# A change to a kernel

A Trainium2 kernel in raw Bass. Each change is traced through the code before it is run; then its result is given, and at the end why.

## The inputs

From the reference program:

~~~python
D_MODEL = 1024
BATCH = 1
SEQ = 1024
DEPTH = 1
DEC_BATCH = 8
DEC_SEQ = 1
PAST_LEN = 1024
PAGE_SIZE = 128
N_META = 16
BLOCK = 128
FOX_HEADS = 8
FOX_DH = 64
FOX_W = FOX_HEADS * FOX_DH
GLA_HEADS = 4
GLA_DK = 64
GLA_DV = 128
GLA_K = GLA_HEADS * GLA_DK
GLA_V = GLA_HEADS * GLA_DV
GLA_RANK = 16
GLA_TAU = 16.0
D_FF = ((-(-8 * D_MODEL // 3) + 255) // 256) * 256
LN_EPS = 1e-5
NORM_EPS = 1e-6
NEG_INF = -1e30
ALPHA = (2.0 * DEPTH) ** 0.25
BETA = (8.0 * DEPTH) ** -0.25
IN_SPLITS = (FOX_W, FOX_W, FOX_W, FOX_HEADS, GLA_K, GLA_K, GLA_V, GLA_V, GLA_RANK, D_MODEL, D_MODEL)
N_IN = sum(IN_SPLITS)
kernel_name = 'fox_gla_hybrid_step'
_drawn_inputs = setup_inputs
def setup_inputs(seed: int = 0) -> dict:
    key = jax.random.key(seed)
    ks = jax.random.split(key, 24)
    n_pages = PAST_LEN // PAGE_SIZE
    n_used = DEC_BATCH * n_pages
    n_pool = n_used + max(1, n_used // 4)
    nrm = lambda k, shape, s: jax.random.normal(k, shape, jnp.float32) * s
    page_table = jax.random.permutation(ks[5], n_pool)[:n_used].reshape(DEC_BATCH, n_pages).astype(jnp.int32)
    return {
        'x_prompt': nrm(ks[0], (BATCH, SEQ, D_MODEL), 1.0),
        'x_sample': nrm(ks[1], (DEC_BATCH, DEC_SEQ, D_MODEL), 1.0),
        'cache_k': nrm(ks[2], (DEPTH, n_pool, PAGE_SIZE, FOX_HEADS, FOX_DH), 1.0),
        'cache_v': nrm(ks[3], (DEPTH, n_pool, PAGE_SIZE, FOX_HEADS, FOX_DH), 1.0),
        'cache_lf': jax.nn.log_sigmoid(nrm(ks[4], (DEPTH, n_pool, PAGE_SIZE, FOX_HEADS), 1.0)),
        'state_gla': nrm(ks[6], (DEPTH, DEC_BATCH, GLA_HEADS, GLA_DK, GLA_DV), 1.0),
        'page_table': page_table,
        'meta': nrm(ks[7], (N_META, D_MODEL), 1.0),
        'w_in': nrm(ks[8], (DEPTH, D_MODEL, N_IN), D_MODEL ** -0.5),
        'b_f': nrm(ks[9], (DEPTH, FOX_HEADS), 0.1),
        'w_a2': nrm(ks[10], (DEPTH, GLA_RANK, GLA_K), GLA_RANK ** -0.5),
        'b_a': nrm(ks[11], (DEPTH, GLA_K), 0.1),
        'gla_norm_g': 1.0 + nrm(ks[12], (DEPTH, GLA_DV), 0.1),
        'w_pa': nrm(ks[13], (DEPTH, FOX_W, D_MODEL), FOX_W ** -0.5),
        'w_pb': nrm(ks[14], (DEPTH, GLA_V, D_MODEL), GLA_V ** -0.5),
        'w_o': nrm(ks[15], (DEPTH, D_MODEL, D_MODEL), D_MODEL ** -0.5 * BETA),
        'ln1_g': 1.0 + nrm(ks[16], (DEPTH, D_MODEL), 0.1),
        'ln1_b': nrm(ks[17], (DEPTH, D_MODEL), 0.05),
        'w_gate': nrm(ks[18], (DEPTH, D_MODEL, D_FF), D_MODEL ** -0.5),
        'w_up': nrm(ks[19], (DEPTH, D_MODEL, D_FF), D_MODEL ** -0.5),
        'w_down': nrm(ks[20], (DEPTH, D_FF, D_MODEL), D_FF ** -0.5 * BETA),
        'ln2_g': 1.0 + nrm(ks[21], (DEPTH, D_MODEL), 0.1),
        'ln2_b': nrm(ks[22], (DEPTH, D_MODEL), 0.05),
    }
def setup_inputs(seed=0):
    import zlib
    import numpy as np
    out = dict(_drawn_inputs(seed))
    spreads = {}
    factors = {'gla_norm_g': 3.72}
    for name, (base, spread) in spreads.items():
        noise = np.random.default_rng([zlib.crc32(name.encode()), seed]).standard_normal(out[name].shape)
        drawn = base * np.exp(spread * noise) if base else spread * noise
        out[name] = jnp.asarray(drawn.astype(out[name].dtype))
    for name, factor in factors.items():
        out[name] = (out[name] * factor).astype(out[name].dtype)
    return out
~~~

## The kernel

This version passes the check below. Parts that the changes do not touch are left out, as marked.

~~~python
from contextlib import ExitStack
import numpy as np
import concourse.bass as bass
from concourse import mybir
F32 = mybir.dt.float32
F32R = mybir.dt.float32r
BF16 = mybir.dt.bfloat16
I32 = mybir.dt.int32
ALU = mybir.AluOpType
ACT = mybir.ActivationFunctionType
AX = mybir.AxisListType.X
P = 128
D = 1024
KT = D // P
META, SEQ, NB = 16, 1024, 8
TP = META + SEQ
T = TP + NB
NT = 9
TAIL = TP - 8 * P
CHUNKS = [(0, 352), (352, 352), (704, 344)]
FH, DH = 8, 64
# ... lines 22 to 27 left out
PAGE, NPAGE = 128, 8
# ... lines 29 to 39 left out
RING = 3
# ... lines 41 to 48 left out
def width(t):
    return P if t < 8 else TAIL
SEG = 384
SEGS = -(-TP // SEG)
NI = 2 * NT
PER_SEG = SEG // P
GROUPS = 2 * SEGS
def probability_tiles():
    out = []
    for k in range(GROUPS):
        h, s = divmod(k, SEGS)
        q0, q1 = SEG * s, min(SEG * (s + 1), TP)
        n = -(-q1 // P)
        for t in range(n):
            c0 = max(q0, P * t)
            out.append((k, t, h, t, c0, q1 - c0, t == n - 1))
    return out
# ... lines 66 to 74 stand in the diff
    def loop(self, register, per):
        self.base, self.at, self.per = list(self.n), register, per
    def end(self, times):
        assert [a - b for a, b in zip(self.n, self.base)] == self.per, (self.n, self.base, self.per)
        self.n = [b + times * p for b, p in zip(self.base, self.per)]
        self.at, self.per = None, [0] * 8
    def before(self, b):
        return self.n[b] + (self.at * self.per[b] if self.at is not None and self.per[b] else 0)
    def after(self, b):
        return self.n[b] + 1 + (self.at * self.per[b] if self.at is not None and self.per[b] else 0)
# ... lines 85 to 92 stand in the diff
FFN_PER = [5, 5, 5, 5, 5, 5, 3, 3]
MEAN_BANKS, SQ_BANKS = [6, 7, 6], [7, 6, 7]
A3, B3 = [0, 1, 2], [3, 4, 5]
OUT_BANKS = [6, 7, 0, 1, 2, 3, 4, 5]
SILU = ACT.Silu
KV_STORES = 6
def build(nc, IN, OUT):
    es = ExitStack()
    with es:
        sems = {}
        def sem(name):
            if name not in sems:
                sems[name] = es.enter_context(nc.semaphore(name))
            return sems[name]
        bank_full = [sem(f"bank_full{b}") for b in range(8)]
        bank_free = [sem(f"bank_free{b}") for b in range(8)]
        raw_loaded = [sem(f"raw_loaded{s}") for s in range(RING)]
        psum = es.enter_context(nc.psum_tensor("psum", [P, 8, 512], F32))
# ... lines 111 to 118 left out
        def region(offset, limit):
            at = [offset]
# ... lines 121 to 130 left out
        identr = keep("identr", [P, P], F32R)
# ... lines 132 to 161 left out
        negc, lones = b("negc", [FH, TP]), b("lones", [FH, TP])
        a, b, c = at_a(), at_b(), at_c()
        alrT = c("alrT", [RANK, T])
        sq_tok, sk_tok, sv_tok = c("sq_tok", [NB, FW]), c("sk_tok", [NB, FW]), c("sv_tok", [NB, FW])
        svT = c("svT", [P, 4, NB])
        slf = c("slf", [NB, FH])
        C_AFTER = R1 + size([P, T], F32) + 3 * size([NB, FW], F32) + 128 + 32
# ... lines 169 to 175 stand in the diff
        lf_tok = c("lf_tok", [P, NT, FH])
        a, b, c = at_a(), at_b(), region(C_AFTER, RE - C_AFTER)
        kv = [a("kv0", [P, NPAGE, FW]), b("kv1", [P, NPAGE, FW]), c("kv2", [P, NPAGE, FW])]
        ss = c("ss", [P, NB, NPAGE, FH])
# ... lines 180 to 216 left out
        def f(ap):
            return ap.bitcast(F32)
        def apart(engine):
            engine.sem_inc(sem(f"apart_{str(engine.engine).split('.')[-1]}"), 1)
# ... lines 221 to 223 left out
        def _(sp):
            def small(dst, src):
                sp.dma_start(dst, src, allow_slow_non_contiguous=True).then_inc(sem("params_loaded"), 16)
            def halves(slot, parts):
                for dst, src in parts:
                    sp.dma_start(dst, src).then_inc(raw_loaded[slot], 16)
            def columns(slot, w, col):
                src = w.rearrange("(k p) n -> p k n", p=P)
                dst = raw[:, slot, :].rearrange("p (k n) -> p k n", n=P)
# ... lines 233 to 256 left out
            dst = raw[:, 0, :].rearrange("p (k n) -> p k n", n=P)
# ... lines 258 to 270 left out
            def spread(j):
                sp.dma_start(cb[:, :, :], negc_dram[bass.ds(2 * j, 2), :].partition_broadcast(P))\
                    .then_inc(sem("cb_loaded"), 16)
# ... lines 274 to 278 left out
            with sp.Fori(1, 4) as j:
# ... lines 280 to 282 left out
                sp.wait_ge(sem("scores_read"), NI * j)
# ... lines 284 to 288 left out
            def page(n, p):
                at = n * NPAGE + p
# ... lines 291 to 322 left out
            def merge_panels(m):
# ... lines 324 to 328 left out
                dst = raw[:, 0, :].rearrange("p (k n) -> p k n", n=P)
# ... lines 330 to 337 left out
            with sp.Fori(0, FGROUPS) as g:
# ... lines 339 to 341 left out
                for m in range(2):
                    panel_free(PAN_FFN + 6 * g + 4 + m)
                    slot = (4 + m) % RING
                    dst = raw[:, slot, :].rearrange("p (k n) -> p k n", k=2)
# ... lines 346 to 348 left out
        def _(pool):
# ... lines 350 to 374 left out
            pool.tensor_copy(identr[:, :], ident[:, :]).then_inc(made, 1)
# ... lines 376 to 380 left out
            def split(s, use, p):
# ... lines 382 to 384 left out
                apart(pool)
                pool.tensor_copy(wh[:, s, :], raw[:, s, :]).then_inc(sem("panel_high"), 1)
                pool.wait_ge(sem("panel_high"), p + 1)
                pool.tensor_tensor(wl[:, s, :], raw[:, s, :], f(wh[:, s, :]), ALU.subtract)\
# ... lines 389 to 395 left out
        def _(pe):
            B = Banks()
            mm = nc.tensor.matmul
            def take(b):
                if isinstance(B.before(b), int) and B.before(b) == 0:
                    return
                pe.wait_ge(bank_free[b], B.before(b))
            def give(b, ins):
                ins.then_inc(bank_full[b], 1)
# ... lines 405 to 411 stand in the diff
                    b = banks[c]
                    take(b)
                    if before_chunk is not None:
                        before_chunk(c)
                    out = psum[:, b, 0:cw]
                    for n, k in enumerate(ks):
                        w = (wt(wh, slot, k), wt(wl, slot, k))
                        x = [h[:, xs[1][n], c0:c0 + cw] for h in xs[0]]
                        first = mm(out, w[0], x[0], start=(n == 0), stop=False)
                        if release and c == 0 and n == 0:
# ... lines 422 to 428 stand in the diff
            for t in range(NT):
                rows = P if t < 8 else TAIL + NB
                pe.wait_ge(sem(f"x_loaded{t}"), 32 if t in (0, 8) else 16)
# ... lines 432 to 441 left out
            for b in range(8):
                settled(b)
            job(0, 0, A3, ALL8, X8, release=False)
            take(3)
            pe.wait_ge(sem("lf_ready"), 1)
            for t in range(NT):
                w = width(t)
# ... lines 449 to 454 left out
            for t in range(NT):
                w = width(t)
# ... lines 457 to 459 left out
            def turn(parts, banks, extra):
                def one(out, src, cols):
                    if len(src) == 1:
                        return nc.tensor.transpose(out, src[0][:, cols], ident[:, :])
                    mm(out, src[0][:, cols], identr[:, :], start=True, stop=False)
                    return mm(out, src[1][:, cols], identr[:, :], start=False, stop=True)
                for g, b in enumerate(banks):
                    take(b)
                    for t in range(4 * g, min(4 * g + 4, NT)):
                        w = width(t)
                        last = one(psum[0:w, b, (t - 4 * g) * P:(t - 4 * g + 1) * P], parts,
                                   slice(t * P, t * P + w))
                    if g == 2:
                        for m, e in enumerate(extra):
                            last = one(psum[0:NB, b, (m + 1) * P:(m + 2) * P], e, slice(TP, T))
                    give(b, last)
# ... lines 476 to 492 stand in the diff
                                  kh[rows, c0:c1], start=True, stop=(c1 != nk))
                    d0 = i * P - c0
# ... lines 495 to 503 stand in the diff
                    pe.wait_ge(sem("max_split"), GROUPS * j + k + 1)
                    for q in range(PER_SEG):
                        n = PER_SEG * k + q
# ... lines 507 to 520 stand in the diff
                        apart(pe)
                    out, off = psum[0:w, b, 0:n], c0 % SEG
                    keys, queries = slice(P * t, P * t + w), slice(c0, c0 + n)
                    mm(out, kh[rows, keys], qh[rows, queries], start=True, stop=False)
                    mm(out, kh[rows, keys], ql[rows, queries], start=False, stop=False)
                    mm(out, kl[rows, keys], qh[rows, queries], start=False, stop=False)
                    diagonal = c0 == P * t
                    last = mm(out, onesr[:, 0:w], nmT[:, k % 2, off:off + n], start=False, stop=not diagonal)
                    if diagonal:
                        m = min(P, n)
                        last = mm(psum[0:w, b, 0:m], identb[0:w, 0:w], early[0:w, 0:m], start=False,
                                  stop=True)
                    last.then_inc(sem("tile_full"), 1)
                def mix(x):
# ... lines 535 to 570 stand in the diff
                settled(6)
                last = mm(bank(b), ident[0:NB, n:n + 1].to_broadcast([NB, P]), sq_tok[:, :], start=True,
                          stop=True)
                give(b, last)
            take(2)
            pe.wait_ge(sem("dself_ready"), 1)
            last = mm(psum[:, 2, 0:64], ones[0:NB, :], dself[:, :, :].rearrange("a b h -> a (b h)"),
# ... lines 578 to 584 left out
            mm(bank(3), ones[:, :], flat(lfs), start=True, stop=False)
            mm(bank(3), low[:, :], flat(lfp), start=False, stop=False)
            last = mm(psum[:, 3, :].rearrange("q (b p h) -> q b p h", b=NB, p=NPAGE), ones[0:NB, :],
# ... lines 588 to 602 left out
            def sample_values(n):
# ... lines 604 to 621 left out
            with pe.Fori(0, 2) as i:
# ... lines 623 to 646 left out
                def within(c):
                    n, b = width(c), 2 * (c % 2)
                    cols = slice(c * P, c * P + n)
# ... lines 650 to 661 left out
                def outputs(c):
                    n, b = width(c), 4 + c % 2
                    take(b)
                    settled(2 * (c % 2))
                    if c > 0:
                        pe.wait_ge(sem("stp_ready"), 8 * i + c)
                    for h in range(2):
                        o = psum[:, b, h * P:h * P + n]
                        last = mm(o, vb_tok[0:n, c, h * P:(h + 1) * P], gsc[0:n, c % 2, h, 0:n], start=True,
                                  stop=(c == 0))
                        if c > 0:
                            last = mm(o, stp[:, c % 2, h, :], qe[:, c * P:c * P + n], start=False, stop=True)
                    give(b, last)
# ... lines 675 to 715 left out
            for m in range(KT):
                job(PAN_O + m, (PAN_O + m) % RING, (A3, B3)[m % 2], ALL8, ((oh, ol), ALL8),
                    before_chunk=(lambda c: pe.wait_ge(sem("mixed_split"), 2 * (c + 1))) if m == 0 else None)
# ... lines 719 to 734 left out
            with pe.Fori(0, FGROUPS) as g:
# ... lines 736 to 744 left out
                for c, (c0, cw) in enumerate(CHUNKS):
                    pe.wait_ge(sem("hidden_split"), 6 * g + 4 + c)
                    for m in range(KT):
                        b = OUT_BANKS[m]
                        take(b)
                        slot = (4 + m // 4) % RING
# ... lines 751 to 773 left out
        def _(act):
            B = Banks()
            do = nc.scalar.activation
            def filled(b):
                act.wait_ge(bank_full[b], B.after(b))
            def read(b, ins):
                ins.then_inc(bank_free[b], 1)
                B.use(b)
            def settled(b):
                act.wait_ge(bank_free[b], B.before(b))
# ... lines 784 to 786 left out
            for n in range(2 * NT):
# ... lines 788 to 791 left out
                do(xh[:, 4 * g:4 * g + 4, t * P:t * P + rows], src, ACT.Copy).then_inc(sem("xh_ready"), 1)
# ... lines 793 to 803 left out
            do(fe[:, :], fe[:, :], ACT.Exp, scale=-1.0).then_inc(sem("fe"), 1)
            act.wait_ge(sem("fe"), 2)
            do(fe[:, :], fe[:, :], ACT.Ln, bias=1.0).then_inc(sem("fe"), 1)
            skip([3, 4])
            settled(3)
# ... lines 809 to 812 left out
            act.dma_start(lf_out[8 * P:TP, :], lf_tok[0:TAIL, 8, :]).then_inc(sem("lf_stored"), 16)
            act.dma_start(OUT["lf_sample"][0, :, 0, :], slf[:, :]).then_inc(sem("lf_stored"), 16)
            with act.Fori(0, 4) as j:
                B.loop(j, PAIR_PER)
                def high_halves(dst, banks, scale, also=None):
                    for c, (c0, cw) in enumerate(CHUNKS):
                        filled(banks[c])
                        if c == 2 and also is not None:
                            also(banks[c])
                        do(dst[:, c0:c0 + cw], psum[:, banks[c], 0:cw], ACT.Copy, scale=scale)\
                            .then_inc(sem("qkv_high"), 1)
                        B.use(banks[c])
                high_halves(qh, A3, DH ** -0.5)
                high_halves(kh, B3, 1.0)
# ... lines 827 to 833 stand in the diff
                    if g < 2:
                        read(b, do(vx[:, 4 * g:4 * g + 4, :].rearrange("p t (b c) -> p t b c", c=DH)[:, :, 0:3:2, :],
                                   bank(b).rearrange("p (t h c) -> p t h c", t=4, h=2), ACT.Copy))
                    else:
                        do(sv_tok[:, bass.ds(P * j, P)], psum[0:NB, b, P:2 * P], ACT.Copy)\
                            .then_inc(sem("sv_ready"), 1)
                        read(b, do(vx[0:TAIL, 8, :].rearrange("p (b c) -> p b c", c=DH)[:, 0:3:2, :],
                                   psum[0:TAIL, b, 0:P].rearrange("p (h c) -> p h c", h=2), ACT.Copy))
                for b in V_TURN + K_TURN:
                    settled(b)
# ... lines 844 to 846 left out
                act.dma_start(o[8 * P:TP, bass.ds(P * j, P)], k_tok[0:TAIL, 8, :])\
                    .then_inc(sem("kv_stored"), 16)
                o = OUT["v_prompt"][0, 0].rearrange("t h d -> t (h d)")
                for h in range(2):
                    act.dma_start(o[0:8 * P, bass.ds(P * j + DH * h, DH)].rearrange("(t p) c -> p t c", p=P),
                                  vx[:, 0:8, 2 * DH * h:2 * DH * h + DH]).then_inc(sem("kv_stored"), 16)
                    act.dma_start(o[8 * P:TP, bass.ds(P * j + DH * h, DH)],
                                  vx[0:TAIL, 8, 2 * DH * h:2 * DH * h + DH]).then_inc(sem("kv_stored"), 16)
# ... lines 855 to 863 stand in the diff
                        .then_inc(sem("oh_ready"), 1)
                act.wait_ge(sem("nck_ready"), j + 1)
                row_copy(0)
# ... lines 867 to 879 stand in the diff
                B.end(4)
            act.wait_ge(sem("sv_ready"), 4)
            settled(6)
            act.dma_start(OUT["v_sample"][0, :, 0, :, :].rearrange("b h d -> b (h d)"), sv_tok[:, :])\
# ... lines 884 to 887 left out
            for n in range(NB):
                for p in range(NPAGE):
                    at = n * NPAGE + p
                    r = act.value_load(pages[0:1, at:at + 1], min_val=0, max_val=NPOOL - 1)
# ... lines 892 to 896 left out
            do(spr[:, :, :], spr[:, :, :], ACT.Exp).then_inc(sem("sprobs_ready"), 1)
            do(ss[:, :, :, :], ss[:, :, :, :], ACT.Exp).then_inc(sem("sprobs_ready"), 1)
            skip([6, 7] + [n % 2 for n in range(NB)])
            act.wait_ge(sem("samples_done"), 1)
            with act.Fori(0, 2) as i:
# ... lines 902 to 910 left out
                do(gy[:, :], gy[:, :], ACT.Exp, scale=-1.0).then_inc(sem("gy_ln"), 1)
                act.wait_ge(sem("gy_ln"), 2 * i + 1)
                do(gy[:, :], gy[:, :], ACT.Ln, bias=1.0).then_inc(sem("gy_ln"), 1)
                act.wait_ge(sem("lg_ready"), i + 1)
                do(eg[:, :], gx[:, TP:T], ACT.Exp, scale=1.0 / TAU).then_inc(sem("eg_ready"), 1)
                act.wait_ge(sem("gd_ready"), 2 * i + 2)
                do(gy[:, 0:TP], gx[:, 0:TP], ACT.Exp, scale=-1.0 / TAU).then_inc(sem("decays"), 1)
                act.wait_ge(sem("decays"), 3 * i + 1)
                do(gx[:, 0:TP], gx[:, 0:TP], ACT.Exp, scale=1.0 / TAU).then_inc(sem("decays"), 1)
                act.wait_ge(sem("gl_ready"), i + 1)
                do(gl[:, :, :], gl[:, :, :], ACT.Exp, scale=1.0 / TAU).then_inc(sem("decays"), 1)
# ... lines 922 to 933 left out
                def values_turned(v):
                    for g, b in enumerate(G_VTURN[v]):
                        filled(b)
                        cols = slice(v * P, (v + 1) * P)
# ... lines 938 to 940 left out
                        else:
                            do(vs_tok[:, cols], psum[0:NB, b, P:2 * P], ACT.Copy).then_inc(sem("vs_ready"), 1)
# ... lines 943 to 947 left out
                for c, (c0, cw) in enumerate(CHUNKS):
                    b, full = v1[c]
                    act.wait_ge(bank_full[b], full)
                    do(gvT[:, c0:c0 + cw], psum[:, b, 0:cw], ACT.Copy).then_inc(bank_free[b], 1)
# ... lines 952 to 960 left out
                for c in range(NT + 1):
                    if c < NT:
                        skip([2 * (c % 2), 6 + c % 2])
                    if c > 0:
# ... lines 965 to 968 left out
                        do(go[:, :, q * P:q * P + n], src, ACT.Copy).then_inc(sem("go_ready"), 1)
# ... lines 970 to 973 left out
                do(go[:, :, TP:T], src, ACT.Copy).then_inc(sem("go_ready"), 1)
                read(G_OS, do(gsq[:, :, TP:T], src, ACT.Square))
                act.wait_ge(sem("state_ready"), NT * i + NT)
# ... lines 977 to 986 left out
                for h in range(2):
                    for c, (c0, cw) in enumerate(CHUNKS):
                        b = (A3, B3)[h][c]
                        filled(b)
                        read(b, do(gsq[:, h, c0:c0 + cw], psum[:, b, 0:cw], ACT.Sqrt, scale=1.0 / GDV,
                                   bias=eps[:, 0:1]))
# ... lines 993 to 996 left out
            for h in range(GH):
                do(oh[:, 4 + h, :], gated[:, h, :], ACT.Copy).then_inc(sem("og_high"), 1)
# ... lines 999 to 1018 left out
            def norm(tag, eps_col, gain, shift, high):
# ... lines 1020 to 1030 left out
                def root(c):
# ... lines 1032 to 1034 left out
                    ins = do(yrst[:, c0:c0 + cw], psum[:, b, 0:cw], ACT.Sqrt, scale=1.0 / D,
                             bias=eps[:, eps_col:eps_col + 1])
                    read(b, ins)
                def affine(c):
                    c0, cw = CHUNKS[c]
                    for k in range(KT):
                        if k % 4 == 0:
                            act.wait_ge(sem(f"{tag}_norm"), 2 * c + k // 4 + 1)
                        do(mixed[:, k, c0:c0 + cw], mixed[:, k, c0:c0 + cw], ACT.Identity,
                           scale=lnp[:, gain, k:k + 1], bias=lnp[:, shift, k:k + 1]).then_inc(sem(f"{tag}_aff"), 1)
                    if high:
                        for q in range(2):
                            act.wait_ge(sem(f"{tag}_aff"), KT * c + 4 * q + 4)
                            do(xh[:, 4 * q:4 * q + 4, c0:c0 + cw], mixed[:, 4 * q:4 * q + 4, c0:c0 + cw],
                               ACT.Copy).then_inc(sem("x1_high"), 1)
# ... lines 1050 to 1060 left out
            for k in range(KT):
                do(mixed[:, k, :], mixed[:, k, :], ACT.Copy, scale=ALPHA).then_inc(sem("y_scaled"), 1)
            with act.Fori(0, FGROUPS) as g:
                B.loop(g, FFN_PER)
                for u in range(2):
# ... lines 1066 to 1069 left out
                    for c, (c0, cw) in enumerate(CHUNKS):
                        n = 3 * u + c
                        act.wait_ge(sem("hidden"), 6 * g + n + 1)
                        do(hh[:, u, c0:c0 + cw], hf[:, n % 2, 0:cw], ACT.Copy).then_inc(sem("hidden_high"), 1)
# ... lines 1074 to 1078 left out
            for t in range(NT):
# ... lines 1080 to 1088 left out
                dst = y_p[t * P:(t + 1) * P, :] if t < 8 else y_s
                act.dma_start(dst, yout[0:w, t % 2, :]).then_inc(sem(f"y_stored{t % 2}"), 16)
# ... lines 1091 to 1095 left out
        def _(dve):
            B = Banks()
            ve = nc.vector
            def filled(b):
                dve.wait_ge(bank_full[b], B.after(b))
            def read(b, ins):
                ins.then_inc(bank_free[b], 1)
                B.use(b)
            def settled(b):
                dve.wait_ge(bank_free[b], B.before(b))
# ... lines 1106 to 1113 left out
            for n in range(2 * NT):
# ... lines 1115 to 1118 left out
                cols = slice(t * P, t * P + rows)
                read(b, ve.tensor_tensor(xl[:, 4 * g:4 * g + 4, cols], src, f(xh[:, 4 * g:4 * g + 4, cols]),
                                         ALU.subtract))
            skip(A3)
            link(ve.memset(lones[:, :], 1.0))
            for b in range(8):
                settled(b)
            link(ve.memset(vx[:, :, DH:2 * DH], 1.0))
            link(ve.memset(nmax[:, :], 0.0))
# ... lines 1128 to 1130 left out
            ve.tensor_tensor(lfT[:, :], lfT[:, :], fe[:, :], ALU.subtract).then_inc(sem("lf_ready"), 1)
            dve.wait_ge(sem("lf_ready"), 1)
            ve.tensor_tensor_scan(negc[:, :], lones[:, :], lfT[:, 0:TP], 0.0, ALU.mult, ALU.subtract)\
                .then_inc(sem("negc_ready"), 1)
            filled(3)
            ve.tensor_copy(slf[:, :], psum[0:NB, 3, NT * FH:(NT + 1) * FH]).then_inc(sem("slf_ready"), 1)
            link(ve.tensor_copy(lf_tok[0:TAIL, 8, :], psum[0:TAIL, 3, 8 * FH:9 * FH]))
            read(3, ve.tensor_copy(lf_tok[:, 0:8, :], psum[:, 3, 0:8 * FH].rearrange("p (t h) -> p t h", h=FH)))
            filled(4)
            link(ve.memset(negc_tok[:, 8, :], 0.0))
            link(ve.tensor_copy(negc_tok[0:TAIL, 8, :], psum[0:TAIL, 4, 8 * FH:9 * FH]))
# ... lines 1142 to 1151 stand in the diff
                            out=dst[:, c0:c0 + cw], in0=psum[:, banks[c], 0:cw], scalar=scale,
                            in1=f(high[:, c0:c0 + cw]), op0=ALU.mult, op1=ALU.subtract))
# ... lines 1154 to 1160 stand in the diff
                        ins = ve.tensor_copy(k_tok[:, 4 * g:4 * g + 4, :],
                                             bank(b).rearrange("p (t c) -> p t c", t=4))
                    else:
                        ve.tensor_copy(sk_tok[:, bass.ds(P * j, P)], psum[0:NB, b, P:2 * P])\
                            .then_inc(sem("stok"), 1)
                        ve.tensor_copy(sq_tok[:, bass.ds(P * j, P)], psum[0:NB, b, 2 * P:3 * P])\
                            .then_inc(sem("stok"), 1)
# ... lines 1168 to 1192 stand in the diff
                        min(SEG, TP - SEG * s)
                    dve.wait_ge(sem("mixed_in"), NTILE * j + TILES_TO[k])
                    ve.reciprocal(of[rows, k % 2, 0:n], psum[sums, 5 + k % 2, 0:n]).then_inc(sem("recip"), 1)
                    dve.wait_ge(sem("recip"), GROUPS * j + k + 1)
                    ve.tensor_tensor(of[rows, k % 2, 0:n], of[rows, k % 2, 0:n], psum[rows, 5 + k % 2, 0:n],
                                     ALU.mult).then_inc(sem("o_read"), 1)
                def outputs_low(k):
                    dve.wait_ge(sem("oh_ready"), GROUPS * j + k + 1)
                    h, s = divmod(k, SEGS)
                    rows, n = slice(DH * h, DH * h + DH), min(SEG, TP - SEG * s)
# ... lines 1203 to 1218 stand in the diff
            dve.wait_ge(sem("stok"), 8)
            link(ve.tensor_tensor(sqk[:, :], sq_tok[:, :], sk_tok[:, :], ALU.mult))
            link(ve.tensor_reduce(sself[:, :], sqk[:, :].rearrange("b (h d) -> b h d", d=DH), AX, ALU.add))
            def diagonal(src, n):
                ve.tensor_tensor(dself[:, :, :], src[:, :].unsqueeze(1).to_broadcast([NB, NB, FH]),
# ... lines 1224 to 1227 left out
            for n in range(NB):
# ... lines 1229 to 1233 left out
                settled(b)
                ve.tensor_reduce(ss[:, n, :, :], k.rearrange("q p (h d) -> q p h d", d=DH), AX, ALU.add)\
# ... lines 1236 to 1238 left out
            for p in reversed(range(NPAGE - 1)):
                link(ve.tensor_tensor(lfs[:, :, p, :], lfs[:, :, p + 1, :], lfp[:, :, p + 1, :], ALU.add))
            ve.sem_inc(sem("lfs_ready"), 1)
# ... lines 1242 to 1260 left out
            ve.tensor_tensor(spr[:, :, :], sbc[:, :, :], mbc[:, :, :], ALU.subtract).then_inc(sem("sdiff_ready"), 1)
# ... lines 1262 to 1271 left out
            for n in range(NB):
                b = n % 2
                filled(b)
                if n < NB - 3:
                    dve.sem_inc(sem("kv_used"), 1)
# ... lines 1277 to 1300 left out
            with dve.Fori(0, 2) as i:
# ... lines 1302 to 1320 left out
                ve.tensor_tensor(gx[:, :], gx[:, :], gy[:, :], ALU.subtract).then_inc(sem("lg_ready"), 1)
                dve.wait_ge(sem("lg_ready"), i + 1)
                for c in range(NT):
                    cols = slice(c * P, c * P + width(c))
# ... lines 1325 to 1337 left out
                ve.tensor_tensor(gl[:, 1, :], gl[:, 0, :], gl[:, 2, :], ALU.subtract).then_inc(sem("gl_ready"), 1)
# ... lines 1339 to 1351 left out
                for c in range(NT):
                    n, par, b = width(c), c % 2, 2 * (c % 2)
                    filled(b)
                    if c >= 2:
                        dve.wait_ge(bank_full[4 + par], B.before(4 + par))
# ... lines 1357 to 1369 left out
                    dve.wait_ge(sem("kvs_half"), NT * i + c + 1)
# ... lines 1371 to 1376 left out
                    dve.wait_ge(sem("state_ready"), NT * i + c + 1)
                    if c > 0:
                        skip([4 + (c - 1) % 2])
                    if c < NT - 1:
                        if c > 0:
                            dve.wait_ge(bank_full[4 + (c - 1) % 2], B.before(4 + (c - 1) % 2))
# ... lines 1383 to 1392 left out
                dve.wait_ge(bank_full[4 + (NT - 1) % 2], B.before(4 + (NT - 1) % 2))
# ... lines 1394 to 1429 left out
                while steps[0] < PER:
                    steps[0] += 1
                    ve.sem_inc(sem("gla_steps"), 1)
# ... lines 1433 to 1456 left out
            for c, (c0, cw) in enumerate(CHUNKS):
                for q in range(2):
                    dve.wait_ge(sem("mixed_high"), 2 * c + q + 1)
                    four = slice(4 * q, 4 * q + 4)
                    ve.tensor_tensor(ol[:, four, c0:c0 + cw], mixed[:, four, c0:c0 + cw],
                                     f(oh[:, four, c0:c0 + cw]), ALU.subtract).then_inc(sem("mixed_split"), 1)
            dve.wait_ge(sem("mixed_split"), 6)
            n = 0
            for m in range(KT):
                for c, (c0, cw) in enumerate(CHUNKS):
                    b = (A3, B3)[m % 2][c]
                    cols = slice(c0, c0 + cw)
# ... lines 1469 to 1473 left out
                    ve.scalar_tensor_tensor(out=y, in0=f(xl[:, m, cols]), scalar=ALPHA, in1=y,
                                            op0=ALU.mult, op1=ALU.add).then_inc(sem("residual"), 1)
# ... lines 1476 to 1483 left out
            def norm(tag, low_too):
# ... lines 1485 to 1492 left out
                def deviations(c):
# ... lines 1494 to 1502 left out
                    dve.sem_inc(bank_free[b], 1)
                def normalise(c):
                    c0, cw = CHUNKS[c]
                    dve.wait_ge(bank_free[SQ_BANKS[c]], sq_free[c])
# ... lines 1507 to 1513 left out
                def lows(c):
# ... lines 1515 to 1517 left out
                    for q in range(2):
                        four = slice(4 * q, 4 * q + 4)
                        dve.wait_ge(sem("x1_high"), 2 * c + q + 1)
                        ve.tensor_tensor(xl[:, four, c0:c0 + cw], mixed[:, four, c0:c0 + cw],
                                         f(xh[:, four, c0:c0 + cw]), ALU.subtract).then_inc(sem("x1_split"), 1)
# ... lines 1523 to 1533 left out
            with dve.Fori(0, FGROUPS) as g:
                B.loop(g, FFN_PER)
                for u in range(2):
                    skip(A3)
                    for c, (c0, cw) in enumerate(CHUNKS):
# ... lines 1539 to 1545 left out
                        ve.tensor_tensor(hl[:, u, c0:c0 + cw], hf[:, n % 2, 0:cw], f(hh[:, u, c0:c0 + cw]),
                                         ALU.subtract).then_inc(sem("hidden_split"), 1)
                        dve.sem_inc(bank_free[b], 1)
# ... lines 1549 to 1557 left out
            for c, (c0, cw) in enumerate(CHUNKS):
                ve.tensor_reduce(ysum[:, c0:c0 + cw], mixed[:, :, c0:c0 + cw].rearrange("p k t -> p t k"), AX,
                                 ALU.add).then_inc(sem("ln2_sum"), 1)
# ... lines 1561 to 1589 left out
~~~

## The check

Each version is built for the chip and then run in the instruction-level simulator with its race detector on. The run must end, and the outputs must be finite and agree with the reference within bounds. A version can fail by a data race, a semaphore race, a deadlock, NaN or inf, wrong values, a read of memory that it has not written, or a refusal by the build. The simulator fills memory that was never written with NaN and refuses most reads of bytes that still belong to an earlier tile.

## Change 1, to the kernel above

~~~diff
--- before.py
+++ after.py
@@ -66,9 +66,11 @@
 TILES = probability_tiles()
 NTILE = len(TILES)
 TILES_TO = [sum(x[0] <= k for x in TILES) for k in range(GROUPS)]
-ITEM_AT = {3: [0, 1, 2], 6: [0, 2, 4], 9: [0, 3, 6]}
-def group_size(k):
-    return sum(x[0] == k for x in TILES)
+FIRST = [min(x for x in range(NTILE) if TILES[x][0] == k) for k in range(GROUPS)] + [NTILE]
+ITEM_AT = {0: 6, 2: 7, 4: 8, 6: 9, 8: 10, 10: 11, 12: 12, 14: 13, 16: 14, 19: 15, 21: 16, 23: 17}
+ROWS_AT = {1: 1, 7: 2, 15: 3, 18: 4, 25: 5}
+OUT_AT = [x + 4 for x in FIRST[1:GROUPS]]
+ST_BANKS, LAG, RING_P = [3, 4, 7], 2, 4
 class Banks:
     def __init__(self):
         self.n, self.at, self.per = [0] * 8, None, [0] * 8
@@ -85,8 +87,8 @@
     def use(self, b):
         self.n[b] += 1
 XT_BANKS = [(2 * t + g) % 8 for t in range(NT) for g in range(2)]
-K_TURN, V_TURN = [6, 7, 6], [7, 3, 4]
-PAIR_PER = [2, 2, 2, 2, 2, 1, 2, 2]
+K_TURN, V_TURN = [6, 7, 5], [6, 7, 5]
+PAIR_PER = [1, 1, 1, 2, 2, 4, 2, 2]
 G_LG, G_KTURN, G_VTURN = [6, 7, 6], [6, 7, 6], [[7, 6, 7], [6, 7, 6]]
 G_VB, G_OS = [6, 7, 6, 7], 6
 GLA_PER = [9, 4, 8, 4, 9, 8, 15, 11]
@@ -169,7 +171,7 @@
         qh, ql, kh, kl = (a(x, [P, T], F32R) for x in ("qh", "ql", "kh", "kl"))
         cb, vh, vl = b("cb", [P, 2, TP]), b("vh", [P, T], F32R), b("vl", [P, T], F32R)
         vx, k_tok = c("vx", [P, NT, 3 * DH]), c("k_tok", [P, NT, P])
-        pt, of = c("pt", [P, 3, SEG]), c("of", [P, 2, SEG])
+        pt, of = c("pt", [P, RING_P, SEG]), c("of", [P, 2, SEG])
         nmT = c("nmT", [2, 2, SEG], F32R)
         nmax, nms = c("nmax", [P, NI]), c("nms", [P, NI, 2], F32R)
         negc_tok, nck = c("negc_tok", [P, NT, FH]), c("nck", [P, NT, 2])
@@ -405,7 +407,7 @@
                 B.use(b)
             def settled(b):
                 pe.wait_ge(bank_free[b], B.before(b))
-            def job(p, slot, banks, ks, xs, release=True, before_chunk=None):
+            def job(p, slot, banks, ks, xs, release=True, before_chunk=None, half=None, after=None):
                 if p is not None:
                     pe.wait_ge(sem("panel_split"), p + 1)
                 for c, (c0, cw) in enumerate(CHUNKS):
@@ -422,7 +424,11 @@
                             first.then_inc(sem("panel_used"), 1)
                         mm(out, w[0], x[1], start=False, stop=False)
                         last = mm(out, w[1], x[0], start=False, stop=(n == len(ks) - 1))
+                        if half is not None and n == 3:
+                            half(c)
                     give(b, last)
+                    if after is not None:
+                        after(c)
             X8 = ((xh, xl), list(range(8)))
             ALL8 = list(range(8))
             pe.wait_ge(sem("ident_ready"), 1)
@@ -476,17 +482,16 @@
             with pe.Fori(0, 4) as j:
                 B.loop(j, PAIR_PER)
                 p = PAN_QKV + 3 * j
-                job(p, 1, A3, ALL8, X8)
-                job(p + 1, 2, B3, ALL8, X8)
-                job(p + 2, 0, A3, ALL8, X8)
-                def scores(n):
+                def scores(n, at=0):
                     h, i = divmod(n, NT)
                     nq, nk = width(i), min(P * (i + 1), TP)
                     rows = slice(DH * h, DH * h + DH)
                     if n > 0:
                         pe.wait_ge(sem("scores_read"), NI * j + n)
-                        if nq < P:
-                            apart(pe)
+                    if nk > 2 * 512:
+                        pe.wait_ge(sem("rows_ready"), GROUPS * j + sum(x <= at for x in ROWS_AT) + 1)
+                    if nq < P:
+                        apart(pe)
                     for c0 in range(0, nk, 512):
                         c1 = min(c0 + 512, nk)
                         last = mm(psum[0:nq, c0 // 512, 0:c1 - c0], qh[rows, i * P:i * P + nq],
@@ -495,9 +500,6 @@
                     last = mm(psum[0:nq, c0 // 512, d0:d0 + nq], identb[0:nq, 0:nq], later[0:nq, 0:nq],
                               start=False, stop=True)
                     last.then_inc(sem("scores_full"), 1)
-                def group_scores(k):
-                    for n in range(PER_SEG * k, PER_SEG * k + PER_SEG):
-                        scores(n)
                 def rows_of(k):
                     if k > 0:
                         pe.wait_ge(sem("rows_ready"), GROUPS * j + k)
@@ -507,14 +509,16 @@
                         nq = width(n % NT)
                         if nq < P:
                             apart(pe)
-                        last = mm(psum[0:2, 7, q * P:q * P + nq], nms[0:nq, n, :], identr[0:nq, 0:nq],
+                        last = mm(psum[0:2, 2, q * P:q * P + nq], nms[0:nq, n, :], identr[0:nq, 0:nq],
                                   start=True, stop=True)
                     last.then_inc(sem("rows_full"), 1)
                 def tile_scores(x):
                     k, l, h, t, c0, n, _ = TILES[x]
-                    rows, w, b = slice(DH * h, DH * h + DH), width(t), 3 + x % 2
-                    if x >= 2:
-                        pe.wait_ge(sem("probs_ready"), NTILE * j + x - 1)
+                    rows, w, b = slice(DH * h, DH * h + DH), width(t), ST_BANKS[x % 3]
+                    if x >= 3:
+                        pe.wait_ge(sem("probs_ready"), NTILE * j + x - 2)
+                    elif b == 7:
+                        settled(7)
                     if l == 0:
                         pe.wait_ge(sem("rows_ready"), GROUPS * j + k + 1)
                     if w < P:
@@ -535,36 +539,47 @@
                     k, l, h, t, c0, n, end = TILES[x]
                     w, b, off = width(t), 5 + k % 2, c0 % SEG
                     if l == 0 and k >= 2:
-                        pe.wait_ge(sem("o_read"), GROUPS * j + k - 1)
+                        pe.wait_ge(sem("o_read"), GROUPS * j + k)
+                    if x == 0:
+                        for q in (5, 6, 7):
+                            settled(q)
                     pe.wait_ge(sem("probs_ready"), NTILE * j + x + 1)
                     if w < P:
                         apart(pe)
-                    last = mm(psum[:, b, off:off + n], vx[0:w, t, DH * h:DH * h + P], pt[0:w, x % 3, 0:n],
+                    last = mm(psum[:, b, off:off + n], vx[0:w, t, DH * h:DH * h + P], pt[0:w, x % RING_P, 0:n],
                               start=(t == 0), stop=end)
                     last.then_inc(sem("mixed_in"), 1)
+                job(p, 1, A3, ALL8, X8)
+                pe.wait_ge(sem("o_read"), GROUPS * j + 1)
+                job(p + 1, 2, B3, ALL8, X8)
+                def first_scores(c):
+                    if c == 0:
+                        for b in A3:
+                            settled(b)
+                        pe.wait_ge(bank_free[4], B.before(4))
+                        pe.wait_ge(bank_free[3], B.before(3))
+                    if c == 1:
+                        pe.wait_ge(bank_free[5], B.before(5))
+                    scores(2 * c)
+                job(p + 2, 0, B3, ALL8, X8, half=first_scores, after=lambda c: scores(2 * c + 1))
+                turn((kh, kl), K_TURN, [(kh, kl), (qh, ql)])
+                rows_of(0)
                 for b in B3:
                     settled(b)
-                turn((kh, kl), K_TURN, [(kh, kl), (qh, ql)])
-                for b in A3:
-                    settled(b)
-                group_scores(0)
                 turn((vh, vl), V_TURN, [(vh, vl)])
-                group_scores(1)
-                for b in range(8):
-                    settled(b)
-                rows_of(0)
                 for x in range(NTILE):
-                    k, l = TILES[x][0:2]
                     tile_scores(x)
-                    if k + 2 < GROUPS and l in ITEM_AT[group_size(k)]:
-                        scores(PER_SEG * (k + 2) + ITEM_AT[group_size(k)].index(l))
-                    if k + 1 < GROUPS and l == 1:
-                        rows_of(k + 1)
-                    if x > 0:
-                        mix(x - 1)
-                mix(NTILE - 1)
-                pe.wait_ge(sem("o_read"), GROUPS * j + GROUPS)
+                    if x in ITEM_AT:
+                        scores(ITEM_AT[x], x)
+                    if x in ROWS_AT:
+                        rows_of(ROWS_AT[x])
+                    if x >= LAG:
+                        mix(x - LAG)
+                for x in range(NTILE - LAG, NTILE):
+                    mix(x)
+                pe.wait_ge(sem("scores_read"), NI * (j + 1))
                 B.end(4)
+            pe.wait_ge(sem("o_read"), 4 * GROUPS + 1)
             for n in range(NB):
                 b = n % 2
                 take(b)
@@ -827,7 +842,7 @@
                 def sample_values(b):
                     do(svT[:, bass.ds(j, 1), :], psum[:, b:b + 1, TP - CHUNKS[2][0]:T - CHUNKS[2][0]], ACT.Copy)\
                         .then_inc(sem("svT_ready"), 1)
-                high_halves(vh, A3, 1.0, sample_values)
+                high_halves(vh, B3, 1.0, sample_values)
                 skip(K_TURN)
                 for g, b in enumerate(V_TURN):
                     filled(b)
@@ -855,9 +870,9 @@
                 def row_copy(k):
                     act.wait_ge(sem("rows_full"), GROUPS * j + k + 1)
                     n = min(SEG, TP - SEG * (k % SEGS))
-                    do(nmT[:, k % 2, 0:n], psum[0:2, 7, 0:n], ACT.Copy).then_inc(sem("rows_ready"), 1)
+                    do(nmT[:, k % 2, 0:n], psum[0:2, 2, 0:n], ACT.Copy).then_inc(sem("rows_ready"), 1)
                 def outputs_high(k):
-                    act.wait_ge(sem("o_read"), GROUPS * j + k + 1)
+                    act.wait_ge(sem("o_read"), GROUPS * j + k + 2)
                     h, s = divmod(k, SEGS)
                     rows, n = slice(DH * h, DH * h + DH), min(SEG, TP - SEG * s)
                     do(oh[rows, bass.ds(j, 1), SEG * s:SEG * s + n], of[rows, k % 2:k % 2 + 1, 0:n], ACT.Copy)\
@@ -867,13 +882,13 @@
                 for x, (k, l, h, t, c0, n, _) in enumerate(TILES):
                     w = width(t)
                     act.wait_ge(sem("tile_full"), NTILE * j + x + 1)
-                    if x >= 3:
-                        act.wait_ge(sem("mixed_in"), NTILE * j + x - 2)
-                    do(pt[0:w, x % 3, 0:n], psum[0:w, 3 + x % 2, 0:n], ACT.Exp, bias=nck[0:w, t, h:h + 1])\
+                    if x >= RING_P:
+                        act.wait_ge(sem("mixed_in"), NTILE * j + x - RING_P + 1)
+                    do(pt[0:w, x % RING_P, 0:n], psum[0:w, ST_BANKS[x % 3], 0:n], ACT.Exp, bias=nck[0:w, t, h:h + 1])\
                         .then_inc(sem("probs_ready"), 1)
-                    if k + 1 < GROUPS and l == 1:
-                        row_copy(k + 1)
-                    if k > 0 and l == 2:
+                    if x in ROWS_AT:
+                        row_copy(ROWS_AT[x])
+                    if k > 0 and x == OUT_AT[k - 1]:
                         outputs_high(k - 1)
                 outputs_high(GROUPS - 1)
                 act.wait_ge(sem("kv_stored"), KV_STORES * 16 * (j + 1))
@@ -1142,10 +1157,12 @@
             read(4, ve.tensor_copy(negc_tok[:, 0:8, :], psum[:, 4, 0:8 * FH].rearrange("p (t h) -> p t h", h=FH)))
             settled(4)
             dve.sem_inc(sem("negc_turned"), 1)
+            dve.sem_inc(sem("o_read"), 1)
             with dve.Fori(0, 4) as j:
                 B.loop(j, PAIR_PER)
-                def low_halves(dst, high, banks, n, scale):
-                    for c, (c0, cw) in enumerate(CHUNKS):
+                def low_halves(dst, high, banks, n, scale, chunks=(0, 1, 2)):
+                    for c in chunks:
+                        c0, cw = CHUNKS[c]
                         filled(banks[c])
                         dve.wait_ge(sem("qkv_high"), 9 * j + 3 * n + c + 1)
                         read(banks[c], ve.scalar_tensor_tensor(
@@ -1154,7 +1171,38 @@
                 low_halves(ql, qh, A3, 0, DH ** -0.5)
                 low_halves(kl, kh, B3, 1, 1.0)
                 ve.tensor_copy(nck[:, :, :], negc_tok[:, :, bass.ds(2 * j, 2)]).then_inc(sem("nck_ready"), 1)
-                low_halves(vl, vh, A3, 2, 1.0)
+                dve.wait_ge(sem("cb_loaded"), 16 * j + 16)
+                def maxima(n):
+                    h, i = divmod(n, NT)
+                    nq, nk = width(i), min(P * (i + 1), TP)
+                    dve.wait_ge(sem("scores_full"), NI * j + n + 1)
+                    apart(dve)
+                    s = psum[0:nq, 0:3, :].rearrange("p b c -> p (b c)")[:, 0:nk]
+                    ve.tensor_tensor_reduce(out=s, in0=s, in1=cb[0:nq, h, 0:nk], scale=-1.0, scalar=3e38,
+                                            op0=ALU.add, op1=ALU.min, accum_out=nmax[0:nq, n:n + 1])\
+                        .then_inc(sem("scores_read"), 1)
+                def max_split(k):
+                    dve.wait_ge(sem("scores_read"), NI * j + PER_SEG * (k + 1))
+                    cols = slice(PER_SEG * k, PER_SEG * (k + 1))
+                    ve.tensor_copy(nms[:, cols, 0], nmax[:, cols]).then_inc(sem("max_high"), 1)
+                    dve.wait_ge(sem("max_high"), GROUPS * j + k + 1)
+                    ve.tensor_tensor(nms[:, cols, 1], nmax[:, cols], f(nms[:, cols, 0]), ALU.subtract)\
+                        .then_inc(sem("max_split"), 1)
+                def group_maxima(k):
+                    for n in range(PER_SEG * k, PER_SEG * k + PER_SEG):
+                        maxima(n)
+                    max_split(k)
+                maxima(0)
+                low_halves(vl, vh, B3, 2, 1.0, [0])
+                maxima(1)
+                maxima(2)
+                max_split(0)
+                low_halves(vl, vh, B3, 2, 1.0, [1])
+                maxima(3)
+                maxima(4)
+                low_halves(vl, vh, B3, 2, 1.0, [2])
+                maxima(5)
+                max_split(1)
                 for g, b in enumerate(K_TURN):
                     filled(b)
                     if g < 2:
@@ -1168,25 +1216,6 @@
                         ins = ve.tensor_copy(k_tok[0:TAIL, 8, :], psum[0:TAIL, b, 0:P])
                     read(b, ins)
                 skip(V_TURN)
-                dve.wait_ge(sem("cb_loaded"), 16 * j + 16)
-                def maxima(n):
-                    h, i = divmod(n, NT)
-                    nq, nk = width(i), min(P * (i + 1), TP)
-                    dve.wait_ge(sem("scores_full"), NI * j + n + 1)
-                    apart(dve)
-                    s = psum[0:nq, 0:3, :].rearrange("p b c -> p (b c)")[:, 0:nk]
-                    ve.tensor_tensor_reduce(out=s, in0=s, in1=cb[0:nq, h, 0:nk], scale=-1.0, scalar=3e38,
-                                            op0=ALU.add, op1=ALU.min, accum_out=nmax[0:nq, n:n + 1])\
-                        .then_inc(sem("scores_read"), 1)
-                def group_maxima(k):
-                    for n in range(PER_SEG * k, PER_SEG * k + PER_SEG):
-                        maxima(n)
-                    dve.wait_ge(sem("scores_read"), NI * j + PER_SEG * (k + 1))
-                    cols = slice(PER_SEG * k, PER_SEG * (k + 1))
-                    ve.tensor_copy(nms[:, cols, 0], nmax[:, cols]).then_inc(sem("max_high"), 1)
-                    dve.wait_ge(sem("max_high"), GROUPS * j + k + 1)
-                    ve.tensor_tensor(nms[:, cols, 1], nmax[:, cols], f(nms[:, cols, 0]), ALU.subtract)\
-                        .then_inc(sem("max_split"), 1)
                 def outputs(k):
                     h, s = divmod(k, SEGS)
                     rows, sums, n = slice(DH * h, DH * h + DH), slice(DH - DH * h, 2 * DH - DH * h), \
@@ -1203,16 +1232,19 @@
                     cols = slice(SEG * s, SEG * s + n)
                     ve.tensor_tensor(ol[rows, bass.ds(j, 1), cols], of[rows, k % 2:k % 2 + 1, 0:n],
                                      f(oh[rows, bass.ds(j, 1), cols]), ALU.subtract).then_inc(sem("ol_ready"), 1)
-                group_maxima(0)
-                group_maxima(1)
-                for k in range(GROUPS):
-                    if k + 2 < GROUPS:
-                        group_maxima(k + 2)
-                    if k > 0:
-                        outputs_low(k - 1)
+                group_maxima(2)
+                outputs(0)
+                group_maxima(3)
+                outputs_low(0)
+                outputs(1)
+                group_maxima(4)
+                outputs_low(1)
+                outputs(2)
+                group_maxima(5)
+                outputs_low(2)
+                for k in range(3, GROUPS):
                     outputs(k)
-                outputs_low(GROUPS - 1)
-                dve.wait_ge(sem("ol_ready"), GROUPS * (j + 1))
+                    outputs_low(k)
                 dve.wait_ge(sem("kv_stored"), KV_STORES * 16 * (j + 1))
                 B.end(4)
             dve.sem_inc(sem("o_done"), 1)
~~~

### Trace

1. Hunks in order.
- Constants: `FIRST`, `ITEM_AT`, `ROWS_AT`, `OUT_AT`, `ST_BANKS`, `LAG` and `RING_P` drive the tile schedule.
- - `K_TURN` and `V_TURN` move to banks 6, 7, 5, and `PAIR_PER` changes.
- `pt` grows from three to four slots.
- `job` gains `half` and `after`.
- - `scores` gains a `rows_ready` wait; row maxima move from bank 7 to 2; tile scores rotate over 3, 4, 7.
- `mix` waits change with the extra `o_read`; jobs use A3, B3, B3, with scores 0 to 5 inside the third.
- ACT: `vh` from B3, `row_copy` from bank 2, four `pt` slots, new output points.
- DVE: an initial `o_read` increment, maxima mixed into `vl`, reordered outputs, and the per-pair `ol_ready` wait removed.

2. Constants. Tiles per group are 3, 6, 9, 3, 6, 9, so NTILE = 36 and `FIRST` = 0, 3, 9, 18, 21, 27, 36. `OUT_AT` = 7, 13, 22, 25, 31. `ITEM_AT` holds items 6 to 17 once each, and `ROWS_AT` holds groups 1 to 5.

3. Bank counts. The jobs use banks 0, 1, 2 once and 3, 4, 5 twice. The two turns add two uses each to 5, 6, 7. The total 1, 1, 1, 2, 2, 4, 2, 2 equals `PAIR_PER`. ACT counts qh, kh, vh, a K skip and V reads; DVE counts ql, kl, vl, K reads and a V skip. All agree, so `B.end` holds.

4. Do scores 0 to 5 read q and k too early? At c = 0 the PE settles A3 and waits for the first release of banks 4 and 3. The DVE frees those after waiting on `qkv_high`, so qh is complete and kh is complete to column 704. Items 0 to 4 need keys to at most 640. Item 5 needs 768, and c = 1 has waited for bank 5's first release, which is chunk 2. `B.before` is taken before the current `give`, so each count names the k job. This closes.

5. Can the interleaving deadlock? PE order: scores 0, give 3, scores 1, scores 2, give 4, scores 3, scores 4, give 5, scores 5. DVE order: maxima 0, vl 0, maxima 1 and 2, vl 1, maxima 3 and 4, vl 2, maxima 5. Each DVE wait is met by an earlier PE item, and each PE `scores_read` wait by an earlier maximum. `cb_loaded` is wanted earlier, but `spread(j)` for later pairs follows `scores_read >= NI*j`, all from the previous pair. Some SP lines around it are omitted.

6. Bank 2. Items 0 to 7 reach at most key 1024, so they stay in banks 0 and 1, and `[:, 0:nk]` keeps the maxima there too. Item 8 at x = 4 waits for `rows_ready` 6j + 2, so copy 1 has finished. `rows_of(2)` at x = 7 waits for `max_split` 6j + 3, which follows `scores_read` 9. Item 17 at x = 23 waits for 6j + 5, so copy 4 has finished, and `rows_of(5)` follows its maximum. Tile 27 waits for `rows_ready` 6j + 6 before the next pair's q job writes bank 2. No bank 2 conflict remains.

7. nmT has two slots. Copy 2 follows tile 7, after readers 0 to 2. Copy 3 follows tile 15, after 3 to 8. Copy 4 follows tile 18, after 9 to 17. Copy 5 follows tile 25, after 18 to 20. Tiles 3, 9, 18, 21, 27 follow their row groups at x = 1, 7, 15, 18, 25.

8. Tile banks and `pt`. Tile 0 uses settled bank 3, tile 1 bank 4, and tile 2 calls `settled(7)`. Tile 3 waits for `probs_ready` 36j + 1 before reusing bank 3; tile 35 waits for 36j + 33 before bank 7. Exp 4 waits for `mixed_in` 36j + 1 before slot 0, and exp 35 for 36j + 32, which is mix 31. On the PE, mix 31 was issued at x = 33, so no cycle forms. Next pair's slots follow `tile_full`, which the PE raises after all old mixes; the Trainium skill's TensorE page states that matmuls complete in program order.

9. Output accumulators. `o_read` starts at 1. Mix group 2 waits for 6j + 2, meaning output 0 has left bank 5. Group 5 waits for 6j + 5, meaning output 3 has left bank 6. At the next pair, `GROUPS * j + 1` means all earlier outputs are read before bank 5 is written. `outputs_high(k)` waits for k + 2, which is output k. After the loop 25 equals 1 + 24. The indices are consistent.

10. Cycles among three engines. DVE output 0 needs mix 2, issued at x = 4 after item 8; group 3 maxima need items at 6, 8, 10. `outputs_low(0)` needs ACT's copy at 7. Output 1 needs mix 8 at x = 10. Item 13 at 14 needs maximum 12, which follows output 1. Output 2 needs mix 17 at x = 19, before item 16 at 21 asks for maximum 15. Output 3 needs mix 20 at x = 22, before ACT asks at 25. Output 4 needs mix 26 at x = 28, before ACT asks at 31. Every request points backwards.

11. `of` reuse. Output 2 follows low 0, which waited for high 0; output 3 follows low 2 and low 1. Thus both readers of a slot precede its next writer, the DVE one through the `recip` wait of the output between them.

12. V turn and settling. `take(5)`, `take(6)` and `take(7)` wait for DVE's K reads. DVE reaches those after maximum 5, already issued. Mix 0 settles 5, 6, 7, hence `vx` is written. The removed eight-bank settle is covered by A3, B3 and these waits.

13. Does the removed `ol_ready` wait matter? After the final `outputs_low(5)`, DVE waits only for `kv_stored` and then does `dve.sem_inc(sem("o_done"), 1)`. The skill's PSUM page warns that a sequencer increment does not await an engine instruction. `o_done` may therefore rise while `ol` is being formed from `of` and `oh`. Its waiters and their accesses are omitted.

14. What can the printed layout say about that? If the phase's region starts at `C_AFTER`, `vx` and `k_tok` take 6912 + 4608 = 11520 bytes, `pt` takes 6144, so `of` starts at 17664. `kv2` covers only 16384 bytes from `C_AFTER`, so it misses `of`. `ss`, 2048 bytes after it, may meet slot 0, but low 5 reads slot 1, from 19200, and the first printed writer of `ss` is the DVE itself. A later tile there is not printed. No printed access conflicts.

15. Space. `pt` adds 1536 bytes; the region's total cannot be formed. Operands keep their legal engines and memories.

16. Weighing. Bank ownership, counts, rings and cross-engine order close. The riskiest new access visible is the shared bank 2, closed by `GROUPS * j + sum(x <= at for x in ROWS_AT) + 1` and by `max_split`. The weakened `o_done` leaves a possible race with no printed victim. A pass is the forecast, with that reservation.

Verdict before the run: it passes the check (chance of passing: 62 in 100).

### Result

The version deadlocked.

~~~text
DeadlockException: Deadlock detected!
simulate(): machine quiescent with 17 timeline(s) still parked — deadlock:
  Core 0: ACT waits for DVE, DVE waits for ACT.
  The program has branches, so an instruction said to be still to come may never run.
  Core 0: ACT is stuck at I-9771 (FusedRegOps, just before kernel.py:878): o_read (Sem153) is 4 and must be >= 5. DVE I-8176 (TensorTensor, kernel.py:1226) adds 1 on each pass of its loop, and DVE is stuck in that loop at I-9937; 5 more instructions would add to it.
  Core 0: DVE is stuck at I-9937 (FusedRegOps, just before kernel.py:1233): oh_ready (Sem189) is 2 and must be >= 3. ACT I-6266 (Activation, kernel.py:878) adds 1 on each pass of its loop, and ACT is stuck in that loop at I-9771; 4 more instructions would add to it.
  Core 0: PE is stuck at I-3296 (Matmult, kernel.py:549): probs_ready (Sem159) is 26 and must be >= 27. ACT I-6218 (Activation, kernel.py:887) adds 1 on each pass of its loop, and ACT is stuck in that loop 
~~~

## Trying a fix

The first two messages are from pair 0. ACT waits for `o_read` 5, so it is in `outputs_high(3)`; DVE waits for `oh_ready` 3, so it is in `outputs_low(2)`. `FIRST` is 0, 3, 9, 18, 21, 27, 36 and `OUT_AT` is 7, 13, 22, 25, 31. Entry 22 is meant for output 2, but group 3 holds only tiles 18 to 20. At x = 22, k is 4, so `x == OUT_AT[k - 1]` compares 22 with 25. `outputs_high(2)` is never called. ACT calls output 3 at 25, whose `o_read` increment DVE reaches only after `outputs_low(2)`. PE's `probs_ready` 27 is tile 26's exp, behind ACT; its line is cut. The other entries lie in their own groups. A repair must select the output by its `OUT_AT` position; moving 22 into group 3 would instead alter the schedule. `ROWS_AT` needs no such mend, being keyed by x.

~~~diff
--- before.py
+++ after.py
@@ -889,6 +889,6 @@
                     if x in ROWS_AT:
                         row_copy(ROWS_AT[x])
-                    if k > 0 and x == OUT_AT[k - 1]:
-                        outputs_high(k - 1)
+                    if x in OUT_AT:
+                        outputs_high(OUT_AT.index(x))
                 outputs_high(GROUPS - 1)
                 act.wait_ge(sem("kv_stored"), KV_STORES * 16 * (j + 1))
~~~

All five entries now run, and the call after the loop makes six `oh_ready` increments per pair. At 22, output 2 needs mix 17, issued at x = 19, and maximum 14, whose scores come at 16. Output 3 then needs maximum 17, whose scores come at 23, low 2, and mix 20, from x = 22, so ACT's request at 25 closes. No bank count or space changes. The reservation is that `o_done` rises without a wait for `ol_ready`, and its readers are not printed; a race there could now show. Chance of passing: 75 in 100.

The patched version failed with a data race.

~~~text
RaceCondition: Single-core race (core 0)
WRITE(lfp_106) without proper synchronization with prior op READ(of_95) which is DVE instruction #354, but this WRITE is only synchronized with DVE instructions through #353. The current op is SDMA packets on HWDGE queue of Activation (qActDynamicHW) engines 0,1,2,3,4,5,6,7,8,9,10,11,12,13,14,15 (#53 on engine 0).
Prior Instruction I-8329 : DVE TensorTensor out=[dt.float32r@ol_66_set:R[DVE_tmp_8336][[8384, 64], [1, 272]]] in=[dt.float32@of_95_set+49536:[[768, 64], [1, 272]], dt.float32@oh_65_set:R[DVE_tmp_8334][[8384, 64], [1, 272]]] op=AluOpType.subtract  update:S[ol_ready]++1
[cut]
~~~

### A second try, on top of the first

The first fault is gone: the run now passes the stalled outputs and shows the one that step 13 suspected. An ACT-queue DMA writes `lfp` over bytes of `of` that a DVE subtract reads. The message orders that write after DVE only through #353; the read is #354. The operand's 272 columns are 1040 - 768, segment 2, and its increment is `ol_ready`, so it is the subtract in `outputs_low`, most likely of output 5. The change removed `dve.wait_ge(sem("ol_ready"), GROUPS * (j + 1))`, so `o_done` rises from a sequencer increment while that subtract may run. Likely the left-out ACT line before the page loads waits for `o_done`. A repair must order `o_done` after all `GROUPS` = 6 subtracts of four pairs, a count of 24. One wait after the loop does that and keeps the pairs free of it. The message is cut.

~~~diff
--- before.py
+++ after.py
@@ -1248,4 +1248,5 @@
                 dve.wait_ge(sem("kv_stored"), KV_STORES * 16 * (j + 1))
                 B.end(4)
+            dve.wait_ge(sem("ol_ready"), 4 * GROUPS)
             dve.sem_inc(sem("o_done"), 1)
             dve.wait_ge(sem("stok"), 8)
~~~

Each pair raises `ol_ready` six times, so 24 is reached exactly when the last subtract completes, and the wait needs nothing still to come. It also follows `oh_ready`, hence ACT's reads of `of`, and through `o_read` the PE's mixes. No bank count or space changes. The risk is that the page loads are ordered by something other than `o_done`, or that another early reuse of this region follows; the unchanged kernel's order makes both less likely. Chance of passing: 84 in 100.

The patched version passed the check.

The run confirms that both hunks together remove the deadlock and the race; the patched version was not run on a chip. The wait cures the second fault: one wait after four pairs, with no per-pair wait restored. It gives up the overlap of the last subtract with the `o_done` increment. That the page loads follow `o_done` is a guess at left-out lines, which the pass supports but does not show. The first hunk had already removed the reported deadlock in its own run.

## Why change 1 failed

Two rules decide the case. From the code: a wait is met only by an emitted increment, and nothing but the ACT copies raises `oh_ready`. The guard `l == 2` had protected this, since every group has a third tile. A chip would hang too (not run); the Trainium skill's page on debugging hangs lists unsatisfiable semaphore waits as a cause.

The second rule is that a bare `sem_inc`, with neither a wait for that instruction's completion nor a drain before it, is no completion signal for an earlier engine instruction; the skill's PSUM page gives it, as step 13 recalls. Bytes whose last read is an engine instruction's may be handed to another engine or a DMA only when that read is known to be complete, for example after a wait for the increment attached to that read. The per-pair `ol_ready` wait had done this before `o_done`. If the page loads follow `o_done`, as the passing patch suggests, it ordered the last read of `of` before the DMA that writes `lfp` there.

The trace in hindsight. Step 10 failed. Its claim that every request points backwards is false, since it takes each entry of `OUT_AT` as an emitted call. The mix of output 3 does come before ACT asks at 25, but output 3 also follows `outputs_low(2)`, whose wait is never met. Step 2 had the numbers but never placed tile 22 between `FIRST` 21 and 27, which gives k = 4. Step 16 repeats the error where it says that cross-engine order closes.

Steps 13 and 14 came close to the second fault. Step 13 named the removed `ol_ready` wait and the early `o_done`. Step 14 saw that low 5 reads slot 1, beyond `kv2` and the 2048 bytes of `ss`, and noted that a later tile there is not printed. The race run shows `lfp` to be a tile over those bytes. "No printed access conflicts" was therefore no ground for safety, and the forecast of a pass leaned on it. The deadlock hid this race until the first hunk let the run go on. The patched version waits for all 24 lows before `o_done` rises.

To carry over. When a schedule table replaces a per-group position, evaluate the guard at every table entry with the group that tile really belongs to. Here the offset of 4 overruns a group of three tiles, so count the emitted calls against those the consumers wait for. When a change removes a completion wait before a bare increment, treat every later user of the freed bytes as exposed, printed or not, unless another wait or an explicit drain orders it after the last access.
